# A change to a kernel

A Trainium2 kernel in raw Bass. Each change is traced through the code before it is run; then its result is given, and at the end why.

## The inputs

From the reference program:

~~~python
D_MODEL = 1024
BATCH = 1
SEQ = 256
DEPTH = 1
DEC_BATCH = 8
DEC_SEQ = 16
PAST_LEN = 256
CHUNK = 64
S5_WIDTH = 512
S5_GROUP = 16
S5_GROUPS = S5_WIDTH // S5_GROUP
S5_STATE = 64
RET_HEADS = 4
RET_DK = 128
RET_DV = 256
RET_QK = RET_HEADS * RET_DK
RET_V = RET_HEADS * RET_DV
ROPE_BASE = 10000.0
MOE_GROUPS = 4
MOE_EXPERTS = 8
MOE_TOPK = 2
MOE_FF = 256
EPS = 1e-6
IN_SPLITS = (S5_WIDTH, RET_QK, RET_QK, RET_V, RET_V, D_MODEL, D_MODEL)
IN_WIDTH = S5_WIDTH + 2 * RET_QK + 2 * RET_V + 2 * D_MODEL
kernel_name = 'hybrid_s5_retention_hmoe_stream_step'
~~~

The reference program's inputs, by name, type and shape:

~~~text
x_prompt: float32 [1, 256, 1024]
x_sample: float32 [8, 16, 1024]
state_s5_re: float32 [1, 8, 32, 64]
state_s5_im: float32 [1, 8, 32, 64]
state_ret: float32 [1, 8, 4, 128, 256]
c_prompt: float32 [1, 1024]
c_sample: float32 [8, 1024]
w_ada: float32 [1, 1024, 6144]
b_ada: float32 [1, 6144]
norm1: float32 [1, 1024]
norm2: float32 [1, 1024]
w_in: float32 [1, 1024, 5632]
s5_a_re: float32 [1, 32, 64]
s5_a_im: float32 [1, 32, 64]
s5_log_dt: float32 [1, 32]
s5_b_re: float32 [1, 32, 64, 16]
s5_b_im: float32 [1, 32, 64, 16]
s5_c_re: float32 [1, 32, 16, 64]
s5_c_im: float32 [1, 32, 16, 64]
s5_d: float32 [1, 512]
s5_w_glu: float32 [1, 512, 512]
s5_b_glu: float32 [1, 512]
w_s5_out: float32 [1, 512, 1024]
w_ret_out: float32 [1, 1024, 1024]
w_out: float32 [1, 1024, 1024]
w_rg: float32 [1, 1024, 4]
b_rg: float32 [1, 4]
w_re: float32 [1, 4, 1024, 8]
b_re: float32 [1, 4, 8]
w1: float32 [1, 4, 8, 1024, 256]
w3: float32 [1, 4, 8, 1024, 256]
w2: float32 [1, 4, 8, 256, 1024]
final_norm: float32 [1024]
~~~

## The kernel

This version passes the check below. Parts that the changes do not touch are left out, as marked.

~~~python
import numpy as np
import concourse.bass as bass
from concourse import mybir
from contextlib import ExitStack
D = 1024
SEQ = 256
STREAMS = 8
FRAMES = 16
T = 3
NTOK = T * 128
KD = D // 128
S5W = 512
NST = 16
HEADS = 4
DK = 128
DV = 256
GROUPS = 4
EXPERTS = 8
NEXP = GROUPS * EXPERTS
FF = 256
EPS = 1e-6
NCOND = 1 + STREAMS
# ... lines 23 to 27 left out
META = 4
NO_ROW = 4096
V_DT, V_ARE, V_AIM, V_N1, V_N2, V_D, V_BG, V_BR = 0, 16, 32, 48, 56, 64, 68, 72
V_N = 73
# ... lines 32 to 34 left out
R_N = 872
def shape_constants():
# ... lines 37 to 62 left out
    own = (p // FRAMES)[:, None, None] == np.arange(STREAMS)[None, None]
# ... lines 64 to 70 left out
    rec = np.zeros((128, T, 2, META), np.int32)
# ... lines 72 to 74 left out
    empty = np.zeros((MAXPASS * 128, PAIRS, META), np.int32)
    empty[:, :, 0:2] = NO_ROW
# ... lines 77 to 83 stand in the diff
    with ctx:
# ... lines 85 to 101 stand in the diff
            def __call__(self, *shape, dt=None):
                o = self.next
                self.next += int(np.prod(shape))
                assert self.next <= self.end, (self.next, self.end)
# ... lines 106 to 111 stand in the diff
        vecs = keep(76)
        condT = keep(KD, 32)
        modrow = keep(3, 512)
        scsh = keep(4, KD, NCOND)
        adab = keep(512)
        stat = keep(64)
# ... lines 118 to 124 stand in the diff
        vv = at(B0 + 6144, T, 1024)
        gg = at(B0 + 9216, T, 1024)
        gates = at(B0 + 3072, T, 2048)
        x_in = at(B0 + 6144, T, D)
        bbraw = at(B0 + 9216, 2, NST, 32)
# ... lines 130 to 134 left out
        pw = early(2, NST, 40)
# ... lines 136 to 142 stand in the diff
        m4 = work(4, NTOK)
# ... lines 144 to 147 left out
        ct = work(2, NST, 32)
        h0 = work(2, NST, STREAMS)
# ... lines 150 to 156 stand in the diff
        qx = ret(HEADS, STREAMS, 32)
# ... lines 158 to 173 stand in the diff
        lg = route(T, 36)
# ... lines 175 to 207 left out
        yb = at(B0 + 9216, 2, D)
# ... lines 209 to 214 left out
        ps = [ctx.enter_context(nc.psum_tensor(f"bank{i}", [128, 512], f32)) for i in range(8)]
# ... lines 216 to 218 left out
        full = [sem(f"bank{i}_full") for i in range(8)]
# ... lines 220 to 234 stand in the diff
            def __init__(self, eng, own):
                self.eng, self.own = eng, own
            def __call__(self, ins, ready=None, frees=None):
                if frees is not None:
                    b, n = turns[frees]
                    ins.then_inc(free[b], 1)
                    self.eng.wait_ge(free[b], n)
                    return
                s = S[ready] if ready else self.own
                key = ready or id(s)
                tally[key] = tally.get(key, 0) + 1
                ins.then_inc(s, 1)
                self.eng.wait_ge(s, tally[key])
# ... lines 248 to 250 left out
        def turn(name, bank=None):
            if bank is None:
                bank = (0, 1, 2, 3, 7)[rotating[0] % 5]
                rotating[0] += 1
            if uses[bank]:
                nc.tensor.wait_ge(free[bank], uses[bank])
            uses[bank] += 1
            turns[name] = (bank, uses[bank])
            return ps[bank]
        def filled(ins, name):
            ins.then_inc(full[turns[name][0]], 1)
        def multiplied(eng, name):
            b, n = turns[name]
            eng.wait_ge(full[b], n)
            return ps[b]
        def copied(eng, name):
            b, n = turns[name]
            eng.wait_ge(free[b], n)
        panels = ([("ada", 0, j) for j in range(4)] + [("in", p) for p in range(7)] + [("glu", 0)]
# ... lines 270 to 301 stand in the diff
                transposes(("adaT", m), [(128 * c, 128, 128, modrow[:, m, 128 * c:128 * c + 128]) for c in range(4)])
            def tok_gemm(name, key, t, lhs, kt, width=512, lo=0):
                wv = panel(key, kt, width)
                o = turn(name)
                for k in range(kt):
# ... lines 307 to 331 stand in the diff
                transposes(("BT", a), [(128 * r, 128, 128, at(B0 + 10240 + 512 * r + 128 * a, 128)) for r in range(2)])
# ... lines 333 to 340 left out
            def y_sum(i):
# ... lines 342 to 345 left out
                if i == 0:
                    pe.wait_ge(S["ct_in"], 16)
                mm(ps[4][32 * q:32 * q + 32, 0:NTOK], ct[:, 0, i, :], hri[:, i % 2, 0, :], start=True, stop=False)
                ins = mm(ps[4][32 * q:32 * q + 32, 0:NTOK], ct[:, 1, i, :], hri[:, i % 2, 1, :], start=False, stop=True)
                ins.then_inc(S["y_read"], 1)
            b_transposes(0)
            for j in range(18):
# ... lines 353 to 356 left out
                key = ("in", 1 + j // 3)
# ... lines 358 to 367 left out
            pe.wait_ge(S["rope_done"], 4)
# ... lines 369 to 382 stand in the diff
                filled(mm(o[:, 0:DV], kd[:, 1, :], vv[:, 1, lo:lo + DV], start=False, stop=True), ("kvp", h))
                pe.wait_ge(S["kz_ready"], h + 1)
                for b2 in range(4):
                    o = turn(("kvs", h, b2))
# ... lines 387 to 393 stand in the diff
                filled(mm(o[:, DV:2 * DV], sT[:, h % 2, 256:384], vv[:, 1, lo:lo + DV], start=False, stop=True), ("oA", h))
                o = turn(("oB", h), 6)
# ... lines 396 to 408 stand in the diff
            ada(2)
# ... lines 410 to 433 stand in the diff
                        o = turn((name, v, hf))
                        j = hf if m == 1 else 2 + hf
                        filled(mm(o[:, :], spread[:, j, v, :], modrow[:, m, :], start=True, stop=True), (name, v, hf))
            pe.wait_ge(S["spread_in"], 16)
            gate_rows("g1", 1)
# ... lines 439 to 450 stand in the diff
                transposes(("x2T", k), [(128 * t, 128, 128, gg[:, t, 128 * k:128 * k + 128]) for t in range(T)])
            for k in range(KD):
                copied(pe, ("x2T", k))
            pe.wait_ge(S["wr_in"], 16)
            o = turn("router")
            for k in range(KD):
                ins = mm(o[0:36, 0:NTOK], wr[:, k, :], nT[:, k, :], start=k == 0, stop=k == KD - 1)
# ... lines 458 to 466 left out
            for t in range(T):
                for s in range(t + 1):
                    lhs = const[:, C_UP:C_UP + 128] if s == t else const[:, C_ONE:C_ONE + 128]
                    ins = mm(o[:, NEXP * t:NEXP * t + NEXP], lhs, sel[:, s, :], start=s == 0, stop=s == t)
# ... lines 471 to 506 left out
            def down(t, u):
# ... lines 508 to 512 left out
                for hf in range(2):
                    for k in range(2):
                        for e in range(2):
                            o_ = 1024 * k + 512 * hf
                            ins = mm(ps[5 + hf][64 * e:64 * e + 64, :], hT[:, u, k, 64 * e:64 * e + 64],
# ... lines 518 to 537 left out
            with pe.If(passes > 1):
                with pe.Fori(PAIRS // 2, passes * (PAIRS // 2)) as t:
                    for u in range(2):
                        rows_by_channel(t, u)
                        up(t, u)
                        hidden_by_channel(t, u)
# ... lines 544 to 561 stand in the diff
                if u == 0:
                    sp.wait_ge(S["hf_out"], 16)
                free_place(4 * UP + u * 2 * DOWN, 4 * UP + (u + 1) * 2 * DOWN)
                sp.dma_start(wdown[:, u], A["p_down"][u, :, :, :]).then_inc(S[f"down_in{u}"], 16)
            def load(t, m, u):
                sp.wait_ge(S["h_done"], 2 * t + u - 1)
                sp.dma_start(wup[:, u], A["p_up"][2 * m + u, :, :, :]).then_inc(S[f"up_in{u}"], 16)
                sp.wait_ge(S["y_done"], 2 * t + u - 1)
                sp.dma_start(wdown[:, u], A["p_down"][2 * m + u, :, :, :]).then_inc(S[f"down_in{u}"], 16)
# ... lines 571 to 573 left out
            sp.wait_ge(S["np_ready"], 1)
# ... lines 575 to 580 left out
        def _(act):
# ... lines 582 to 604 stand in the diff
            run(A_(disc[:, 2, :], disc[:, 1, :], ACT.Exp), "disc_exp")
            act.wait_ge(S["ang_ready"], 1)
            run(A_(disc[:, 5, :], disc[:, 4, :], ACT.Sin), "disc_sin")
            run(A_(disc[:, 6, :], disc[:, 4, :], ACT.Sin, scale=0.5), "disc_sin")
            def mod_columns(m):
                o = multiplied(act, ("adaT", m)).rearrange("p (c j s) -> p c j s", c=4, j=4)
                pieces = [(h, v, j) for h, v in {0: [(0, 0), (1, 1)], 1: [(1, 2)], 2: [(0, 3)]}[m] for j in range(2)]
# ... lines 612 to 618 stand in the diff
            def bt_copy(a):
                if a == 0:
                    act.wait_ge(S["zeros_ready"], 1)
# ... lines 622 to 676 left out
            act.wait_ge(S["og_ready"], T * HEADS)
            for p in range(7, 11):
                for t in range(T):
                    o = multiplied(act, ("in", p, t))
                    run(A_(gates[:, t, 512 * (p - 7):512 * (p - 7) + 512], o[:, :], ACT.Sigmoid), frees=("in", p, t))
# ... lines 682 to 688 stand in the diff
                    o = multiplied(act, ("g1", v, hf))
# ... lines 690 to 693 left out
            act.wait_ge(S["x2_ready"], 6)
            for t in range(T):
                run(A_(sq2, x2[:, t, :], ACT.Square, accum_out=stat[:, 24 + t:25 + t]), "n2_ssq")
            for v in range(2):
# ... lines 698 to 703 stand in the diff
                for hf in range(2):
                    o = multiplied(act, ("n2", t, hf))
                    run(cp(gg[:, t, 512 * hf:512 * hf + 512], o[:, :]), frees=("n2", t, hf))
                act.dma_start(n2_d[128 * t:128 * t + 128, :], gg[:, t, :]).then_inc(S["n2_out"], 16)
            act.wait_ge(S["e_in_ready"], 2)
            run(A_(e_out, e_in, ACT.Exp), "e_out_ready")
            act.wait_ge(S["n2_out"], 16 * T)
            act.wait_ge(S["np_ready"], 1)
            passes = act.value_load(npi[0:1, 0:1], min_val=1, max_val=MAXPASS)
            def rows_copy(t, u, first=False):
                i = 2 * t + u
                act.wait_ge(S["tr_done"], i + 1)
                if not first:
                    act.wait_ge(S["h_done"], i - 1)
                for c in range(2):
                    cp(at(B0 + u * 1024 + 512 * c, 512), ps[c][:, :]).then_inc(S["xgT_ready"], 1)
# ... lines 720 to 773 left out
        def _(dve):
# ... lines 775 to 777 left out
            def bc(v, axis, n):
                v = v.unsqueeze(axis)
                shape = list(v.shape)
                shape[axis] = n
                return v.broadcast_to(shape)
# ... lines 783 to 803 left out
            dve.wait_ge(S["disc_sin"], 2)
# ... lines 805 to 817 left out
            run(tt(d_(12), d_(9), are, MUL))
# ... lines 819 to 824 stand in the diff
            run(tt(btmp[:, 1], bbraw[:, 1], fim, MUL))
# ... lines 826 to 829 left out
            dve.wait_ge(S["h0_in"], 16)
            for r in range(2):
# ... lines 832 to 858 stand in the diff
                dve.wait_ge(S["rot_ready"], 2 * (i // 2 + 1))
# ... lines 860 to 890 left out
            dve.wait_ge(S["ret_in"], 16)
# ... lines 892 to 904 left out
            for c in range(4):
# ... lines 906 to 913 stand in the diff
                    multiplied(dve, ("kvs", h - 1, 3))
                for t in range(2):
                    run(ts(kd[:, t, :], qk[:, 1, t, ks], rc[:, R_KD + HEADS * t + h:R_KD + HEADS * t + h + 1], None, MUL), "kd_ready")
# ... lines 917 to 939 stand in the diff
                for t in range(T):
                    name = ("oA", h) if t < 2 else ("oB", h)
                    o = ps[turns[name][0]]
                    g = gg[:, t, DV * h:DV * h + DV]
                    run(stt(g, o[:, DV * (t % 2):DV * (t % 2) + DV], stat[:, 51 + t:52 + t], g, MUL, MUL), "og_ready")
                    if t:
                        run(ts(stat[:, 61:62], o[:, 0:1], 0.0, None, MUL), frees=name)
            dve.wait_ge(S["qx_zero"], 1)
            for h in range(HEADS):
                copied(dve, ("qT", h))
                qs = qT[:, h, SEQ:NTOK].rearrange("p (j r f) -> p j r f", r=2, f=FRAMES)
# ... lines 951 to 976 stand in the diff
                    copied(dve, ("g1", v, hf))
# ... lines 978 to 1082 left out
            for t in range(T):
                dve.wait_ge(S["y3_rstd"], t + 1)
                run(stt(yout[:, t, :], x2[:, t, :], stat[:, 57 + t:58 + t], fnorm, MUL, MUL), "yout_ready")
        @block.gpsimd
        def _(pool):
            run = Own(pool, pool_own)
            tt = nc.gpsimd.tensor_tensor
            def bc(v, axis, n):
                v = v.unsqueeze(axis)
# ... lines 1092 to 1097 stand in the diff
            pool.wait_ge(S["const_in"], 16)
            pool.wait_ge(S["x_ms"], 1)
            run(tt(stat[:, 48:51], stat[:, 4:7], half, ALU.pow), "x_rstd")
            pool.wait_ge(S["rotation_ready"], 1)
# ... lines 1102 to 1124 left out
            pool.wait_ge(S["silu_c"], 1)
# ... lines 1126 to 1137 left out
                        run(tt(dst[r], tmp[:, 0], tmp[:, 1], op), "rot_ready" if i else None)
            copied(pool, ("ada", 0))
# ... lines 1140 to 1171 stand in the diff
                pool.dma_start(x2[:, t, :], A["x"][t, :, :]).then_inc(S["x2_in"], 16)
            pool.dma_start(spread, A["c_spread"]).then_inc(S["spread_in"], 16)
            pool.wait_ge(S["n2_ms"], 1)
            run(tt(stat[:, 54:57], stat[:, 32:35], half, ALU.pow), "n2_rstd")
            pool.dma_start(fnorm, A["final_norm"].partition_broadcast(128)).then_inc(S["fn_in"], 16)
            pool.wait_ge(S["empty_out"], 16)
            pool.wait_ge(S["x2_ready"], 6)
# ... lines 1179 to 1249 left out
def kernel(**inputs):
# ... lines 1251 to 1253 left out
    C = np.ascontiguousarray
    l = 0
    G, P, J = 32, 64, 16
    def rows(w, kt, n):
        return w.reshape(kt, 128, n).transpose(1, 0, 2).reshape(128, kt * n)
    def panels(w, kt, width):
        n = w.shape[1] // width
        return C(w.reshape(kt, 128, n, width).transpose(2, 1, 0, 3).reshape(n, 128, kt * width))
    arrays = {}
    arrays["x"] = C(np.concatenate([g["x_prompt"].reshape(-1, D), g["x_sample"].reshape(-1, D)]).reshape(T, 128, D))
    cond = np.zeros((32, D), np.float32)
# ... lines 1265 to 1271 stand in the diff
    arrays["p_ret"] = panels(g["w_ret_out"][l], KD, 512)
# ... lines 1273 to 1287 left out
    bb = np.zeros((128, 2, NST, 32), np.float32)
    ct = np.zeros((128, 2, NST, 32), np.float32)
# ... lines 1290 to 1297 left out
    h0 = np.stack([g[n][l].reshape(STREAMS, NST, 128).transpose(2, 1, 0) for n in ("state_s5_re", "state_s5_im")], 1)
    arrays["h0"] = C(h0.reshape(128, -1))
    arrays["s0"] = C(g["state_ret"][l].transpose(1, 2, 0, 3))
    wr = np.concatenate([g["w_rg"][l], g["w_re"][l].transpose(1, 0, 2).reshape(D, NEXP)], 1)
# ... lines 1302 to 1310 left out
    A = {}
    for name, a in arrays.items():
        A[name] = nc.dram_tensor(f"in_{name}", a.shape, mybir.dt.from_np(a.dtype), kind="ExternalInput").ap()
    outs = {"o_y": (T, 128, D), "o_s5": (128, 2 * NST * NCOND), "o_retp": (HEADS, DK, DV), "o_rets": (HEADS, DK, STREAMS, DV)}
    for name, shape in outs.items():
        A[name] = nc.dram_tensor(f"out_{name}", shape, mybir.dt.float32, kind="ExternalOutput").ap()
# ... lines 1317 to 1319 left out
    s5 = r["out_o_s5"].reshape(128, 2, NST, NCOND).transpose(1, 3, 2, 0).reshape(2, NCOND, G, P)
# ... lines 1321 to 1324 left out
~~~

## The check

Each version is built for the chip and then run in the instruction-level simulator with its race detector on. The run must end, and the outputs must be finite and agree with the reference within bounds. A version can fail by a data race, a semaphore race, a deadlock, NaN or inf, wrong values, a read of memory that it has not written, or a refusal by the build. The simulator fills memory that was never written with NaN and refuses most reads of bytes that still belong to an earlier tile.

## Change 1, to the kernel above

~~~diff
--- before.py
+++ after.py
@@ -77,7 +77,7 @@
     return {"c_keep": c, "c_spread": spread.reshape(128, -1), "c_ret": r, "c_mask": mask, "c_starts": starts,
             "c_rec": rec.reshape(128, -1), "c_empty": empty.reshape(-1, META)}
 def build(nc, A):
-    f32, i32 = mybir.dt.float32, mybir.dt.int32
+    f32, i32, f32r = mybir.dt.float32, mybir.dt.int32, mybir.dt.float32r
     ALU, ACT, AX = mybir.AluOpType, mybir.ActivationFunctionType, mybir.AxisListType
     MUL, ADD, SUB = ALU.mult, ALU.add, ALU.subtract
     ctx = ExitStack()
@@ -85,17 +85,28 @@
         def sem(name):
             return ctx.enter_context(nc.semaphore(name))
         WORDS = 53200
-        mem = ctx.enter_context(nc.sbuf_tensor("mem", [128, WORDS], f32))
-        def at(off, *shape, dt=None):
-            n = int(np.prod(shape))
-            assert off + n <= WORDS, (off, shape)
-            v = mem[:, off:off + n]
-            if dt is not None:
-                v = v.bitcast(dt)
+        WEIGHTS = 24576
+        base = (nc.sbuf_base + 31) // 32 * 32
+        mem = [ctx.enter_context(nc.sbuf_tensor("weights", [128, WEIGHTS], f32)),
+               ctx.enter_context(nc.sbuf_tensor("working", [128, WORDS - WEIGHTS], f32))]
+        def shaped(v, *shape):
             if len(shape) == 1:
                 return v
             names = " ".join(f"d{i}" for i in range(len(shape)))
             return v.rearrange(f"p ({names}) -> p {names}", **{f"d{i}": s for i, s in enumerate(shape)})
+        def at(off, *shape, dt=None):
+            n = int(np.prod(shape))
+            assert off + n <= WEIGHTS or WEIGHTS <= off and off + n <= WORDS, (off, shape)
+            v = mem[0][:, off:off + n] if off < WEIGHTS else mem[1][:, off - WEIGHTS:off - WEIGHTS + n]
+            if dt is not None:
+                v = v.bitcast(dt)
+            return shaped(v, *shape)
+        def part_at(off, *shape):
+            n = int(np.prod(shape))
+            if (off, n) not in part_tensors:
+                part_tensors[off, n] = nc.alloc_sbuf_tensor_at(f"parts{off}", [128, n], f32r, offset=base + 4 * off)
+            return shaped(part_tensors[off, n][:, :], *shape)
+        part_tensors = {}
         class Region:
             def __init__(self, start, end):
                 self.next, self.end = start, end
@@ -106,6 +117,7 @@
                 return at(o, *shape, dt=dt)
         PANEL, EXPERT, RING = 4096, 6144, 5
         SLOTS = 4 * EXPERT
+        assert SLOTS == WEIGHTS
         UP, DOWN = KD * 2 * FF, 2 * D
         keep = Region(SLOTS, WORDS)
         const = keep(C_N)
@@ -118,7 +130,7 @@
         rec = keep(T, 2, META, dt=i32)
         recf = at(keep.next - T * 2 * META, T, 2, META)
         wr = keep(KD, 36)
-        B0 = keep.next
+        B0 = (keep.next + 7) // 8 * 8
         W0 = B0 + 12288
         nT = at(B0, KD, NTOK)
         qk = at(B0 + 3072, 2, T, 512)
@@ -136,7 +148,8 @@
         ptmp = early(2, NST, 8)
         starts = early(NTOK)
         hfin = early(2, NST, NCOND)
-        work = Region(W0, WORDS)
+        rc = at(WORDS - R_N, R_N)
+        work = Region(W0, WORDS - R_N)
         uT = work(4, NTOK)
         rot = work(2, 2, 2, NTOK)
         rtmp = work(2, NTOK)
@@ -150,7 +163,7 @@
         disc = work(24, NST)
         oT = uT
         W1 = W0 + 1536
-        ret = Region(W1, WORDS)
+        ret = Region(W1, WORDS - R_N)
         qT = ret(HEADS, NTOK)
         kT = ret(HEADS, NTOK)
         rtm = at(ret.next, 4, T, HEADS, 64)
@@ -158,16 +171,19 @@
         sT = ret(2, 512)
         kz = ret(STREAMS, 128)
         kd = ret(2, 128)
-        msk = ret(512)
-        rc = ret(R_N)
-        s0 = ret(2, 4, DV)
+        msk = ret(2, 512)
+        s0a = ret(2, 4, DV)
+        s0 = [s0a[:, 0], s0a[:, 1], at(RING * PANEL + 3072, 4, DV)]
         kvo = ret(DV)
         oj = ret(DV)
+        highT = part_at(RING * PANEL, KD, NTOK)
+        nTlow, oTlow, ogTlow = part_at(B0, KD, NTOK), part_at(W0, 4, NTOK), part_at(W1, KD, NTOK)
         out = Region(W1, WORDS)
         ogT = out(KD, NTOK)
         x2 = out(T, D)
         gte = out(2, D)
         spread = out(4, 2, 128)
+        oThigh = part_at(out.next, 4, NTOK)
         fnorm = at(W1, D)
         route = Region(B0 + 3072, B0 + 6144)
         rtT = route(NTOK)
@@ -220,15 +236,15 @@
         free = [sem(f"bank{i}_free") for i in range(8)]
         act_own, dve_own, pool_own = sem("act_own"), sem("dve_own"), sem("pool_own")
         panel_in = [sem(f"panel_in{i}") for i in range(RING)]
-        names = ("const_in cond_in vecs_in x_in starts_in bb_in ct_in h0_in adab_in adab_later_in wr_in rec_in ret_in mask_in "
-                 "s0_in0 s0_in1 spread_in x2_in fn_in meta_in ys_in0 ys_in1 ys_in2 "
-                 "silu_c x_ssq x_ms x_rstd xn_ready disc_exp expin_ready ang_ready disc_sin rotation_ready zeros_ready "
+        names = ("const_in cond_in vecs_in x_in starts_in bb_in ct_in h0_in adab_in adab_later_in wr_in rec_in ret_in mask_in0 mask_in1 "
+                 "s0_in0 s0_in1 s0_in2 spread_in x2_in fn_in meta_in ys_in0 ys_in1 ys_in2 "
+                 "silu_c x_ssq x_ms x_rstd xn_ready scales1 scales3 prompt_xT prompt_x2T disc_exp expin_ready ang_ready disc_sin rotation_ready zeros_ready "
                  "bbar_ready bt_copied decay_ready rot_ready h_ready y_read h_copied z_ready oT_ready rope_done "
-                 "qx_zero qx_ready kd_ready kz_ready sT_ready kvo_ready s0_new o_ssq o_ms o_rstd og_ready merged x2_ready "
+                 "qx_zero qx_ready kd_ready kz_ready o_ssq o_ms o_rstd og_ready merged x2_ready "
                  "n2_ssq n2_ms n2_rstd xn2_ready scsh2_ready e_in_ready e_out_ready sel_ready rows_ready rec_ready np_col "
-                 "np_ready xg_zero up_in0 up_in1 down_in0 down_in1 gathered0 gathered1 scattered0 scattered1 tr_done "
+                 "np_ready xg_zero w_split nT_split oT_split ogT_split mT_split up_in0 up_in1 down_in0 down_in1 gathered0 gathered1 scattered0 scattered1 tr_done "
                  "xgT_ready h_done silu_ready hs_ready hTp_done hT_ready y_done y_copied gate_copied gidx_copied sidx_copied x3_ready y3_ssq y3_ms "
-                 "y3_rstd yout_ready hf_out kv_out s0_out n2_out empty_out recs_out y_out").split()
+                 "y3_rstd yout_ready hf_out kv_out s0_out0 s0_out1 s0_out2 n2_out empty_out recs_out y_out").split()
         S = {n: sem(n) for n in names}
         tally = {}
         class Own:
@@ -270,32 +286,50 @@
                   + [("ada", m, j) for m in (1, 2) for j in range(4)] + [("in", p) for p in range(7, 11)]
                   + [("s5", 0)] + [("ret", h) for h in range(2)] + [("out", h) for h in range(2)])
         panel_at = {p: i for i, p in enumerate(panels)}
+        LATE = panels.index(("in", 7))
+        late = panels[LATE:]
+        place = [i % RING if i < LATE else (i - LATE) % 3 for i in range(len(panels))]
+        arrival = [place[:i].count(place[i]) + 1 for i in range(len(panels))]
         last_turn = {}
         src = {"ada": A["p_ada"], "in": A["p_in"], "glu": A["p_glu"], "s5": A["p_s5"], "ret": A["p_ret"], "out": A["p_out"]}
         def panel(key, kt, width):
-            return at((panel_at[key] % RING) * PANEL, kt, width)
+            return at(place[panel_at[key]] * PANEL, kt, width)
+        def panel_high(key, kt, width):
+            return part_at((3 + late.index(key) % 2) * PANEL, kt, width)
+        def panel_low(key, kt, width):
+            return part_at(place[panel_at[key]] * PANEL, kt, width)
         def panel_arrived(eng, key):
             i = panel_at[key]
-            eng.wait_ge(panel_in[i % RING], 16 * (i // RING + 1))
+            eng.wait_ge(panel_in[place[i]], 16 * arrival[i])
+        def last_users(i, words=None):
+            lo, hi = words or (place[i] * PANEL, (place[i] + 1) * PANEL)
+            found = {}
+            for j in range(i):
+                own = [place[j]] + ([3 + (j - LATE) % 2] if j >= LATE else [])
+                for q in own:
+                    if q * PANEL < hi and (q + 1) * PANEL > lo:
+                        found[q] = j
+            return sorted(set(found.values()))
         block = ctx.enter_context(nc.Block())
         ident = const[:, C_ID:C_ID + 128]
         @block.tensor
         def _(pe):
             mm = nc.tensor.matmul
-            def transposes(name, pieces):
-                o = turn(name)
+            def transposes(name, pieces, bank=None):
+                o = turn(name, bank)
                 for off, n, m, piece in pieces:
                     ins = nc.tensor.transpose(o[0:n, off:off + m], piece, ident[0:m, 0:m])
                 filled(ins, name)
             def ada(m):
-                for j in range(4):
-                    panel_arrived(pe, ("ada", m, j))
-                    last_turn["ada", m, j] = ("ada", m)
                 o = turn(("ada", m))
                 for k in range(KD):
+                    key = ("ada", m, k // 2)
+                    if k % 2 == 0:
+                        panel_arrived(pe, key)
+                        last_turn[key] = ("ada", m)
                     for j in range(4):
-                        ins = mm(o[32 * j:32 * j + 32, :], condT[:, k, :], panel(("ada", m, j), KD, 512)[:, k, :],
-                                 start=k == 0, stop=k == KD - 1)
+                        ins = mm(o[32 * j:32 * j + 32, :], condT[:, k, :],
+                                 panel(key, 2, 2048)[:, k % 2, 512 * j:512 * j + 512], start=k == 0, stop=k == KD - 1)
                 filled(ins, ("ada", m))
             def adaT(m):
                 copied(pe, ("ada", m))
@@ -307,25 +341,43 @@
                     ins = mm(o[:, :], lhs[:, k, 128 * t:128 * t + 128], wv[:, k, lo:lo + 512], start=k == 0, stop=k == kt - 1)
                 filled(ins, name)
                 last_turn[key] = name
-            def chan_gemm(name, key, c, rhs, kt):
+            def split_gemm(name, key, t, high, low, kt, width=512, lo=0, ready=None):
+                whi, wlo = panel_high(key, kt, width), panel_low(key, kt, width)
+                pe.wait_ge(S["w_split"], late.index(key) + 1)
+                o = turn(name)
+                for k in range(kt):
+                    if ready and k % 2 == 0:
+                        pe.wait_ge(S[ready], k // 2 + 1)
+                    for n, (x, w) in enumerate(((high, whi), (high, wlo), (low, whi))):
+                        ins = mm(o[:, :], x[:, k, 128 * t:128 * t + 128], w[:, k, lo:lo + 512],
+                                 start=k == 0 and n == 0, stop=k == kt - 1 and n == 2)
+                filled(ins, name)
+                last_turn[key] = name
+            def chan_gemm(name, key, c, rhs, kt, of=None):
                 wv = panel(key, kt, 512)
                 o = turn(name)
                 for k in range(kt):
+                    if of:
+                        copied(pe, (of, k))
                     ins = mm(o[:, 0:NTOK], wv[:, k, 128 * c:128 * c + 128], rhs[:, k, :], start=k == 0, stop=k == kt - 1)
                 filled(ins, name)
                 last_turn[key] = name
+            def x_transposes(k, bank=None):
+                transposes(("xT", k), [(128 * t, 128, 128, x_in[:, t, 128 * k:128 * k + 128]) for t in range(T)], bank)
+            pe.wait_ge(S["const_in"], 16)
+            pe.wait_ge(S["xn_ready"], T)
+            for k in range(3):
+                x_transposes(k, 4 + k)
+            for k in range(3, 6):
+                x_transposes(k)
             pe.wait_ge(S["silu_c"], 1)
             ada(0)
-            pe.wait_ge(S["const_in"], 16)
             adaT(0)
-            pe.wait_ge(S["xn_ready"], T)
-            for k in range(KD):
-                transposes(("xT", k), [(128 * t, 128, 128, x_in[:, t, 128 * k:128 * k + 128]) for t in range(T)])
-            for k in range(KD):
-                copied(pe, ("xT", k))
+            for k in range(6, KD):
+                x_transposes(k)
             panel_arrived(pe, ("in", 0))
             for c in range(4):
-                chan_gemm(("u", c), ("in", 0), c, nT, KD)
+                chan_gemm(("u", c), ("in", 0), c, nT, KD, "xT" if c == 0 else None)
             def b_transposes(a):
                 if a == 0:
                     pe.wait_ge(S["bbar_ready"], 2)
@@ -369,14 +421,15 @@
             for r, n in ((0, "qT"), (1, "kT")):
                 for h in range(HEADS):
                     transposes((n, h), [(128 * t, 128, 128, qk[:, r, t, 128 * h:128 * h + 128]) for t in range(T)])
-            def head(h):
-                lo = DV * h
+            def scores(h):
                 copied(pe, ("qT", h))
                 copied(pe, ("kT", h))
                 o = turn(("s", h))
                 mm(o[:, 0:256], kT[:, h, 0:128], qT[:, h, 0:256], start=True, stop=True)
                 mm(o[:, 256:384], kT[:, h, 128:256], qT[:, h, 128:256], start=True, stop=True)
                 filled(mm(o[:, 384:512], kT[:, h, 256:384], qT[:, h, 256:384], start=True, stop=True), ("s", h))
+            def head(h):
+                lo = DV * h
                 pe.wait_ge(S["kd_ready"], 2 * (h + 1))
                 o = turn(("kvp", h))
                 mm(o[:, 0:DV], kd[:, 0, :], vv[:, 0, lo:lo + DV], start=True, stop=False)
@@ -387,7 +440,9 @@
                     for r in range(2):
                         ins = mm(o[:, DV * r:DV * r + DV], kz[:, 2 * b2 + r, :], vv[:, 2, lo:lo + DV], start=True, stop=True)
                     filled(ins, ("kvs", h, b2))
-                pe.wait_ge(S["sT_ready"], h + 1)
+                if h + 1 < HEADS:
+                    scores(h + 1)
+                copied(pe, ("s", h))
                 o = turn(("oA", h), 5)
                 mm(o[:, 0:DV], sT[:, h % 2, 0:128], vv[:, 0, lo:lo + DV], start=True, stop=True)
                 mm(o[:, DV:2 * DV], sT[:, h % 2, 128:256], vv[:, 0, lo:lo + DV], start=True, stop=False)
@@ -396,13 +451,15 @@
                 mm(o[:, 0:DV], sT[:, h % 2, 384:512], vv[:, 2, lo:lo + DV], start=True, stop=False, skip_group_check=True)
                 pe.wait_ge(S["qx_ready"], 2 * HEADS)
                 for half in range(2):
-                    pe.wait_ge(S[f"s0_in{half}"], 16 * (h + 1))
+                    n = 2 * h + half
+                    pe.wait_ge(S[f"s0_in{n % 3}"], 16 * (n // 3 + 1))
                     for b in range(4):
                         b8 = 4 * half + b
                         j = 32 * (b8 // 2)
-                        ins = mm(o[j:j + 32, 0:DV], qx[:, h, b8, :], s0[:, half, b, :], start=False, stop=b8 == 7,
+                        ins = mm(o[j:j + 32, 0:DV], qx[:, h, b8, :], s0[n % 3][:, b, :], start=False, stop=b8 == 7,
                                  skip_group_check=True)
                 filled(ins, ("oB", h))
+            scores(0)
             head(0)
             adaT(1)
             head(1)
@@ -410,24 +467,20 @@
             head(2)
             adaT(2)
             head(3)
+            pe.wait_ge(S["nT_split"], 1)
             for p in range(7, 11):
-                panel_arrived(pe, ("in", p))
                 for t in range(T):
-                    tok_gemm(("in", p, t), ("in", p), t, nT, KD)
+                    split_gemm(("in", p, t), ("in", p), t, highT, nTlow, KD)
             pe.wait_ge(S["og_ready"], T * HEADS)
             for k in range(KD):
                 transposes(("ogT", k), [(128 * t, 128, 128, gg[:, t, 128 * k:128 * k + 128]) for t in range(T)])
-            panel_arrived(pe, ("s5", 0))
-            pe.wait_ge(S["oT_ready"], 4)
+            pe.wait_ge(S["oT_split"], 1)
             for hf in range(2):
                 for t in range(T):
-                    tok_gemm(("ya", hf, t), ("s5", 0), t, oT, 4, 1024, 512 * hf)
-            for k in range(KD):
-                copied(pe, ("ogT", k))
+                    split_gemm(("ya", hf, t), ("s5", 0), t, oThigh, oTlow, 4, 1024, 512 * hf)
             for hf in range(2):
-                panel_arrived(pe, ("ret", hf))
                 for t in range(T):
-                    tok_gemm(("yb", hf, t), ("ret", hf), t, ogT, KD)
+                    split_gemm(("yb", hf, t), ("ret", hf), t, highT, ogTlow, KD, ready="ogT_split")
             def gate_rows(name, m):
                 for v in range(2):
                     for hf in range(2):
@@ -439,12 +492,9 @@
             pe.wait_ge(S["merged"], 6)
             for k in range(KD):
                 transposes(("mT", k), [(128 * t, 128, 128, gates[:, t, 128 * k:128 * k + 128]) for t in range(T)])
-            for k in range(KD):
-                copied(pe, ("mT", k))
             for hf in range(2):
-                panel_arrived(pe, ("out", hf))
                 for t in range(T):
-                    tok_gemm(("wo", hf, t), ("out", hf), t, nT, KD)
+                    split_gemm(("wo", hf, t), ("out", hf), t, highT, nTlow, KD, ready="mT_split")
             gate_rows("g2", 2)
             pe.wait_ge(S["xn2_ready"], T)
             for k in range(KD):
@@ -544,18 +594,21 @@
                         down(t, u)
         @block.sync
         def _(sp):
+            for t in range(T):
+                sp.dma_start(x_in[:, t, :], A["x"][t, :, :]).then_inc(S["x_in"], 16)
             for i, key in enumerate(panels):
-                if i >= RING:
-                    multiplied(sp, last_turn[panels[i - RING]])
+                if key == ("ada", 2, 2):
+                    sp.wait_ge(S["s0_in0"], 16 * 2)
+                if key == ("in", 8):
+                    sp.wait_ge(S["s0_in1"], 16 * 3)
+                for j in last_users(i):
+                    multiplied(sp, last_turn[panels[j]])
                 n = 2048 if key[0] == "glu" else PANEL
                 d = src[key[0]][4 * key[1] + key[2] if key[0] == "ada" else key[1], :, :]
-                sp.dma_start(mem[:, (i % RING) * PANEL:(i % RING) * PANEL + n], d).then_inc(panel_in[i % RING], 16)
-            placed = set()
+                sp.dma_start(at(place[i] * PANEL, n), d).then_inc(panel_in[place[i]], 16)
             def free_place(lo, hi):
-                for i in range(len(panels) - RING, len(panels)):
-                    if (i % RING) * PANEL < hi and (i % RING + 1) * PANEL > lo and i not in placed:
-                        multiplied(sp, last_turn[panels[i]])
-                        placed.add(i)
+                for j in last_users(len(panels), (lo, hi)):
+                    multiplied(sp, last_turn[panels[j]])
             for u in range(2):
                 free_place(u * 2 * UP, (u + 1) * 2 * UP)
                 sp.dma_start(wup[:, u], A["p_up"][u, :, :, :]).then_inc(S[f"up_in{u}"], 16)
@@ -582,23 +635,22 @@
             run = Own(act, act_own)
             A_ = nc.scalar.activation
             cp = nc.scalar.copy
+            act.dma_start(vecs[:, 0:V_N], A["vecs"]).then_inc(S["vecs_in"], 16)
             act.dma_start(condraw, A["condT"]).then_inc(S["cond_in"], 16)
-            for t in range(T):
-                act.dma_start(x_in[:, t, :], A["x"][t, :, :]).then_inc(S["x_in"], 16)
-            act.dma_start(vecs[:, 0:V_N], A["vecs"]).then_inc(S["vecs_in"], 16)
             act.dma_start(const, A["c_keep"]).then_inc(S["const_in"], 16)
             act.dma_start(adab, A["b_ada"][0, :, :]).then_inc(S["adab_in"], 16)
-            act.dma_start(bbraw, A["bb"]).then_inc(S["bb_in"], 16)
-            act.dma_start(starts, A["c_starts"]).then_inc(S["starts_in"], 16)
-            act.dma_start(ct, A["ct"]).then_inc(S["ct_in"], 16)
-            act.dma_start(h0, A["h0"]).then_inc(S["h0_in"], 16)
-            act.dma_start(wr, A["w_router"]).then_inc(S["wr_in"], 16)
-            act.dma_start(rec, A["c_rec"]).then_inc(S["rec_in"], 16)
             act.wait_ge(S["cond_in"], 16)
             run(A_(condT, condraw, ACT.Silu), "silu_c")
             act.wait_ge(S["x_in"], 16 * T)
             for t in range(T):
                 run(A_(sqj, x_in[:, t, :], ACT.Square, accum_out=stat[:, t:t + 1]), "x_ssq")
+            act.dma_start(bbraw, A["bb"]).then_inc(S["bb_in"], 16)
+            act.dma_start(starts, A["c_starts"]).then_inc(S["starts_in"], 16)
+            act.dma_start(h0, A["h0"]).then_inc(S["h0_in"], 16)
+            act.dma_start(ct, A["ct"]).then_inc(S["ct_in"], 16)
+            act.dma_start(wr, A["w_router"]).then_inc(S["wr_in"], 16)
+            act.dma_start(rec, A["c_rec"]).then_inc(S["rec_in"], 16)
+            act.dma_start(rc, A["c_ret"]).then_inc(S["ret_in"], 16)
             act.wait_ge(S["vecs_in"], 16)
             run(A_(disc[:, 0, :], vecs[:, V_DT:V_DT + NST], ACT.Exp), "disc_exp")
             act.wait_ge(S["expin_ready"], 1)
@@ -612,7 +664,14 @@
                 for n, (half, vec, j) in enumerate(pieces):
                     run(cp(scsh[:, vec, 4 * j:4 * j + 4, :], o[:, :, 2 * half + j, 0:NCOND]),
                         frees=("adaT", m) if n == len(pieces) - 1 else None)
+            def modulate(name, sc, sh):
+                act.wait_ge(S[f"scales{sc}"], 1)
+                for k in range(KD):
+                    o = multiplied(act, (name, k))
+                    run(A_(nT[:, k, 0:SEQ], o[:, 0:SEQ], ACT.Identity, scale=scsh[:, sc, k, 0:1], bias=scsh[:, sh, k, 0:1]),
+                        f"prompt_{name}")
             mod_columns(0)
+            modulate("xT", 1, 0)
             for c in range(4):
                 o = multiplied(act, ("u", c))
                 run(cp(uT[:, c, :], o[:, 0:NTOK]), frees=("u", c))
@@ -682,7 +741,8 @@
             for k in range(KD):
                 o = multiplied(act, ("ogT", k))
                 run(cp(ogT[:, k, :], o[:, 0:NTOK]), frees=("ogT", k))
-            act.wait_ge(S["s0_out"], 16 * 2 * HEADS)
+            for r, n in enumerate((3, 3, 2)):
+                act.wait_ge(S[f"s0_out{r}"], 16 * n)
             act.wait_ge(S["kv_out"], 16 * HEADS)
             for v in range(2):
                 for hf in range(2):
@@ -698,6 +758,7 @@
                 for hf in range(2):
                     o = multiplied(act, ("g2", v, hf))
                     run(cp(gte[:, v, 512 * hf:512 * hf + 512], o[:, :]), frees=("g2", v, hf))
+            modulate("x2T", 3, 2)
             o = multiplied(act, "router")
             run(A_(rtT[0:36, :], o[0:36, 0:NTOK], ACT.Identity, bias=vecs[0:36, V_BR:V_BR + 1]), frees="router")
             for t in range(T):
@@ -819,6 +880,27 @@
             run(tt(d_(13), d_(8), aim, MUL))
             run(tt(d_(12), d_(12), d_(13), SUB))
             run(tt(d_(12), d_(12), d_(10), MUL))
+            def mod_rows(m):
+                o = multiplied(dve, ("ada", m))
+                if m == 0:
+                    dve.wait_ge(S["adab_in"], 16)
+                else:
+                    dve.wait_ge(S["adab_later_in"], 16 * m)
+                run(tt(modrow[:, m, :], o[:, :], adab, ADD), frees=("ada", m))
+            def scales(vec, norm, m):
+                copied(dve, ("adaT", m))
+                run(stt(scsh[:, vec], scsh[:, vec], 1.0, bc(vecs[:, norm:norm + KD], 2, NCOND), ADD, MUL), f"scales{vec}")
+            def modulate(name, sc, sh):
+                for k in range(KD):
+                    o = multiplied(dve, (name, k))
+                    dve.wait_ge(S[f"prompt_{name}"], k + 1)
+                    smp = nT[:, k, SEQ:NTOK].rearrange("p (b f) -> p b f", f=FRAMES)
+                    run(tt(smp, o[:, SEQ:NTOK].rearrange("p (b f) -> p b f", f=FRAMES),
+                           bc(scsh[:, sc, k, 1:NCOND], 2, FRAMES), MUL))
+                    run(tt(smp, smp, bc(scsh[:, sh, k, 1:NCOND], 2, FRAMES), ADD), frees=(name, k))
+            mod_rows(0)
+            scales(1, V_N1, 0)
+            modulate("xT", 1, 0)
             fre, fim = bc(d_(11), 2, 32), bc(d_(12), 2, 32)
             dve.wait_ge(S["bb_in"], 16)
             run(tt(btmp[:, 0], bbraw[:, 0], fre, MUL))
@@ -832,27 +914,6 @@
                 run(tt(h0[:, r], h0[:, r], bc(d_(2), 2, STREAMS), MUL))
             dve.wait_ge(S["ct_in"], 16)
             run(ts(ct[:, 1], ct[:, 1], -1.0, None, MUL))
-            def mod_rows(m):
-                o = multiplied(dve, ("ada", m))
-                if m == 0:
-                    dve.wait_ge(S["adab_in"], 16)
-                else:
-                    dve.wait_ge(S["adab_later_in"], 16 * m)
-                run(tt(modrow[:, m, :], o[:, :], adab, ADD), frees=("ada", m))
-            def scales(vec, norm, m):
-                copied(dve, ("adaT", m))
-                run(stt(scsh[:, vec], scsh[:, vec], 1.0, bc(vecs[:, norm:norm + KD], 2, NCOND), ADD, MUL))
-            def modulate(name, sc, sh):
-                for k in range(KD):
-                    o = multiplied(dve, (name, k))
-                    run(ts(nT[:, k, 0:SEQ], o[:, 0:SEQ], scsh[:, sc, k, 0:1], scsh[:, sh, k, 0:1], MUL, ADD))
-                    smp = nT[:, k, SEQ:NTOK].rearrange("p (b f) -> p b f", f=FRAMES)
-                    run(tt(smp, o[:, SEQ:NTOK].rearrange("p (b f) -> p b f", f=FRAMES),
-                           bc(scsh[:, sc, k, 1:NCOND], 2, FRAMES), MUL))
-                    run(tt(smp, smp, bc(scsh[:, sh, k, 1:NCOND], 2, FRAMES), ADD), frees=(name, k))
-            mod_rows(0)
-            scales(1, V_N1, 0)
-            modulate("xT", 1, 0)
             def state_tile(i):
                 tre, tim = rot[:, (i // 2) % 2, 0, i % 2, :], rot[:, (i // 2) % 2, 1, i % 2, :]
                 m = [m4[:, n, :] for n in range(4)]
@@ -906,8 +967,15 @@
                 copied(dve, ("glu", c))
                 run(tt(oT[:, c, :], uT[:, c, :], zT[:, c, :], MUL), "oT_ready")
             mod_rows(1)
-            def retention(h):
-                lg_ = float(np.log(1.0 - 2.0 ** (-5.0 - h)))
+            def split(v, high, low, ready):
+                run(nc.vector.tensor_copy(high, v))
+                run(tt(low, v, high, SUB), ready)
+            def split_panel(n):
+                panel_arrived(dve, late[n])
+                for j in last_users(LATE + n, ((3 + n % 2) * PANEL, (4 + n % 2) * PANEL)):
+                    multiplied(dve, last_turn[panels[j]])
+                split(panel(late[n], PANEL, 1), panel_high(late[n], PANEL, 1), panel_low(late[n], PANEL, 1), "w_split")
+            def keys_and_scores(h):
                 ks = slice(128 * h, 128 * h + 128)
                 if h:
                     multiplied(dve, ("kvp", h - 1))
@@ -917,23 +985,24 @@
                 run(tt(kz, bc(qk[:, 1, 2, ks], 1, STREAMS),
                        bc(rc[:, R_ZM + STREAMS * h:R_ZM + STREAMS * h + STREAMS], 2, 128), MUL), "kz_ready")
                 o = multiplied(dve, ("s", h))
-                dve.wait_ge(S["mask_in"], 16 * (h + 1))
+                dve.wait_ge(S[f"mask_in{h % 2}"], 16 * (h // 2 + 1))
                 if h >= 2:
                     multiplied(dve, ("oB", h - 2))
-                run(tt(sT[:, h % 2, :], o[:, :], msk, MUL), "sT_ready")
-                run(ts(stat[:, 61:62], o[:, 0:1], 0.0, None, MUL), frees=("s", h))
+                run(tt(sT[:, h % 2, :], o[:, :], msk[:, h % 2, :], MUL), frees=("s", h))
+            def retention(h):
+                lg_ = float(np.log(1.0 - 2.0 ** (-5.0 - h)))
                 o = multiplied(dve, ("kvp", h))
                 if h:
                     dve.wait_ge(S["kv_out"], 16 * h)
-                run(nc.vector.tensor_copy(kvo, o[:, 0:DV]), "kvo_ready")
-                run(ts(stat[:, 61:62], o[:, 0:1], 0.0, None, MUL), frees=("kvp", h))
+                run(nc.vector.tensor_copy(kvo, o[:, 0:DV]), frees=("kvp", h))
+                if h + 1 < HEADS:
+                    keys_and_scores(h + 1)
                 multiplied(dve, ("oB", h))
                 for b2 in range(4):
                     o = multiplied(dve, ("kvs", h, b2))
-                    st = s0[:, b2 // 2, 2 * (b2 % 2):2 * (b2 % 2) + 2, :]
+                    st = s0[(2 * h + b2 // 2) % 3][:, 2 * (b2 % 2):2 * (b2 % 2) + 2, :]
                     run(stt(st, st, float(np.exp(lg_ * FRAMES)), o.rearrange("p (b d) -> p b d", b=2), MUL, ADD),
-                        "s0_new")
-                    run(ts(stat[:, 61:62], o[:, 0:1], 0.0, None, MUL), frees=("kvs", h, b2))
+                        frees=("kvs", h, b2))
                 dve.wait_ge(S["o_ssq"], T * (h + 1))
                 run(ts(stat[:, 28:31], stat[:, 8 + T * h:11 + T * h], 1.0 / DV, EPS, MUL, ADD), "o_ms")
                 dve.wait_ge(S["o_rstd"], h + 1)
@@ -951,26 +1020,52 @@
                 xi = bc(rc[:, R_XI + FRAMES * h:R_XI + FRAMES * h + FRAMES], 1, 4)
                 for r in range(2):
                     run(tt(qx[:, h, r::2, FRAMES * r:FRAMES * r + FRAMES], qs[:, :, r, :], xi, MUL), "qx_ready")
+            keys_and_scores(0)
             retention(0)
             retention(1)
+            multiplied(dve, ("glu", 3))
+            dve.wait_ge(S["hf_out"], 16)
+            split(nT, highT, nTlow, "nT_split")
             mod_rows(2)
             retention(2)
+            split_panel(0)
             retention(3)
+            split_panel(1)
             scales(3, V_N2, 2)
+            for r, n in enumerate((3, 3, 2)):
+                dve.wait_ge(S[f"s0_out{r}"], 16 * n)
+            dve.wait_ge(S["kv_out"], 16 * HEADS)
+            split(oT, oThigh, oTlow, "oT_split")
+            for n in range(2, 5):
+                split_panel(n)
+            multiplied(dve, ("in", 10, T - 1))
+            for k in range(0, KD, 2):
+                copied(dve, ("ogT", k))
+                copied(dve, ("ogT", k + 1))
+                split(ogT[:, k:k + 2, :], highT[:, k:k + 2, :], ogTlow[:, k:k + 2, :], "ogT_split")
             for hf in range(2):
                 for t in range(T):
+                    if (hf, t) == (0, 2):
+                        split_panel(5)
                     o = multiplied(dve, ("ya", hf, t))
                     copied(dve, ("in", 7 + hf, t))
                     ga = gates[:, t, 512 * hf:512 * hf + 512]
                     run(tt(ga, ga, o[:, :], MUL), frees=("ya", hf, t))
             for hf in range(2):
                 for t in range(T):
+                    if t == 0:
+                        split_panel(6 + hf)
                     o = multiplied(dve, ("yb", hf, t))
                     copied(dve, ("in", 9 + hf, t))
                     ga = gates[:, t, 512 * hf:512 * hf + 512]
                     gb = gates[:, t, 1024 + 512 * hf:1536 + 512 * hf]
                     run(tt(gb, gb, o[:, :], MUL), frees=("yb", hf, t))
                     run(tt(ga, ga, gb, ADD), "merged")
+            for k in range(0, KD, 2):
+                copied(dve, ("mT", k))
+                copied(dve, ("mT", k + 1))
+                split(nT[:, k:k + 2, :], highT[:, k:k + 2, :], nTlow[:, k:k + 2, :], "mT_split")
+            split_panel(8)
             dve.wait_ge(S["x2_in"], 16 * T)
             for v in range(2):
                 for hf in range(2):
@@ -1092,6 +1187,7 @@
                 shape = list(v.shape)
                 shape[axis] = n
                 return v.broadcast_to(shape)
+            pool.wait_ge(S["x_in"], 16 * T)
             pool.dma_start(meta_d, A["c_empty"]).then_inc(S["empty_out"], 16)
             run(nc.gpsimd.memset(btp, 0.0), "zeros_ready")
             half = const[:, C_HALF:C_HALF + 3]
@@ -1140,32 +1236,38 @@
             pool.dma_start(adab, A["b_ada"][1, :, :]).then_inc(S["adab_later_in"], 16)
             copied(pool, ("y", 3))
             pool.wait_ge(S["h_copied"], 2 * NST)
-            pool.dma_start(rc, A["c_ret"]).then_inc(S["ret_in"], 16)
+            for h in range(2):
+                pool.dma_start(msk[:, h, :], A["c_mask"][h, :, :]).then_inc(S[f"mask_in{h}"], 16)
+            def states_in(n):
+                pool.dma_start(s0[n % 3], A["s0"][n // 2, :, 4 * (n % 2):4 * (n % 2) + 4, :]).then_inc(S[f"s0_in{n % 3}"], 16)
+            states_in(0)
+            states_in(1)
+            pool.wait_ge(S["hf_out"], 16)
+            states_in(2)
+            pool.wait_ge(S["rope_done"], 4)
+            run(nc.gpsimd.memset(qx, 0.0), "qx_zero")
             pool.wait_ge(S["adab_later_in"], 16)
             copied(pool, ("ada", 1))
             pool.dma_start(adab, A["b_ada"][2, :, :]).then_inc(S["adab_later_in"], 16)
-            for hf in range(2):
-                pool.dma_start(s0[:, hf], A["s0"][0, :, 4 * hf:4 * hf + 4, :]).then_inc(S[f"s0_in{hf}"], 16)
-            pool.wait_ge(S["rope_done"], 4)
-            run(nc.gpsimd.memset(qx, 0.0), "qx_zero")
-            pool.dma_start(msk, A["c_mask"][0, :, :]).then_inc(S["mask_in"], 16)
             for h in range(HEADS):
-                pool.wait_ge(S["kvo_ready"], h + 1)
-                if h + 1 < HEADS:
-                    pool.dma_start(msk, A["c_mask"][h + 1, :, :]).then_inc(S["mask_in"], 16)
+                copied(pool, ("kvp", h))
+                if h + 2 < HEADS:
+                    copied(pool, ("s", h))
+                    pool.dma_start(msk[:, h % 2, :], A["c_mask"][h + 2, :, :]).then_inc(S[f"mask_in{h % 2}"], 16)
                 pool.dma_start(A["o_retp"][h, :, :], kvo).then_inc(S["kv_out"], 16)
-                for hf in range(2):
-                    pool.wait_ge(S["s0_new"], 4 * h + 2 * hf + 2)
-                    pool.dma_start(A["o_rets"][h, :, 4 * hf:4 * hf + 4, :], s0[:, hf]).then_inc(S["s0_out"], 16)
-                for hf in range(2):
-                    if h + 1 < HEADS:
-                        pool.wait_ge(S["s0_out"], 16 * (2 * h + 2))
-                        pool.dma_start(s0[:, hf], A["s0"][h + 1, :, 4 * hf:4 * hf + 4, :]).then_inc(S[f"s0_in{hf}"], 16)
+                for n in (2 * h, 2 * h + 1):
+                    copied(pool, ("kvs", h, 2 * (n % 2) + 1))
+                    pool.dma_start(A["o_rets"][h, :, 4 * (n % 2):4 * (n % 2) + 4, :], s0[n % 3]).then_inc(S[f"s0_out{n % 3}"], 16)
+                for n in (2 * h + 3, 2 * h + 4):
+                    if n < 2 * HEADS:
+                        pool.wait_ge(S[f"s0_out{n % 3}"], 16 * (n // 3))
+                        states_in(n)
                 pool.wait_ge(S["o_ms"], h + 1)
                 if h:
                     pool.wait_ge(S["og_ready"], T * h)
                 run(tt(stat[:, 51:54], stat[:, 28:31], half, ALU.pow), "o_rstd")
-            pool.wait_ge(S["s0_out"], 16 * 2 * HEADS)
+            for r, n in enumerate((3, 3, 2)):
+                pool.wait_ge(S[f"s0_out{r}"], 16 * n)
             pool.wait_ge(S["kv_out"], 16 * HEADS)
             pool.wait_ge(S["og_ready"], T * HEADS)
             for t in range(T):
@@ -1265,7 +1367,7 @@
     cond[0] = g["c_prompt"][0]
     cond[1:NCOND] = g["c_sample"]
     arrays["condT"] = C(cond.T.reshape(KD, 128, 32).transpose(1, 0, 2).reshape(128, -1))
-    arrays["p_ada"] = panels(g["w_ada"][l], KD, 512)
+    arrays["p_ada"] = C(g["w_ada"][l].reshape(4, 2, 128, 3, 2048).transpose(3, 0, 2, 1, 4).reshape(12, 128, -1))
     arrays["p_in"] = panels(g["w_in"][l], KD, 512)
     arrays["p_glu"] = panels(g["s5_w_glu"][l], 4, 512)
     arrays["p_s5"] = panels(g["w_s5_out"][l], 4, 1024)
~~~

### Trace

1. The hunks, in order.
- `f32r` is added. `mem` becomes two tensors, split at word 24576. `at` asserts on that seam, and `part_at` lays float32r tensors at `base + 4 * off`.
- `B0` is rounded to 8 words. `rc` moves to the top 872 words, and `work` and `ret` end below it. `msk` is doubled. `s0` becomes three slots, the third at 20480+3072.
- `highT`, the three in-place low views and `oThigh` are added. Semaphores are renamed and added.
- Panels get `place`, `arrival`, `last_users` and float32r high and low views.
- PE: `ada` runs by k, `split_gemm` is new, x transposes use banks 4 to 6, and `scores(h+1)` moves inside `head(h)`.
- SP: loads x, with two extra waits and a new `free_place`.
- ACT: DMA order changes and it modulates the prompt half.
- DVE: splits are added, `keys_and_scores` is separated and the dummy PSUM frees for `s`, `kvp` and `kvs` are dropped.
- Pool: mask and state streaming are reworked. Host: `p_ada` layout changes.

2. Addresses. `weights` takes 24576 words, and 98304 bytes is a multiple of 32, so `working` follows directly and `base + 4*off` names the same bytes in both. The total stays 53200 words, 212800 bytes. `B0` is a multiple of 8, and so are W0 = B0+12288 and W1 = W0+1536. `ret` sums to 1536+1536+1024+1024+1024+256+1024+2048+256+256 = 9984 words. `oThigh` spans W1+9216 to W1+10752, and `part_at` has no bound check. Apart from `const`, `keep` takes 76+256+1536+288+512+64+24+288 = 3044. The `ret` assertion needs C_N ≤ 900, while `oThigh` needs C_N ≤ about 1004. A build that passes the assertion therefore also fits `oThigh`. C_N itself is left out.

3. The `p_ada` layout. The reshape `(4,2,128,3,2048)` transposed by `(3,0,2,1,4)` gives block 4m+j, holding k = 2j and 2j+1 for columns 2048m onward. PE reads `panel(key, 2, 2048)[:, k % 2, 512*j:...]` with key k//2. For k=5 that is block 2, row half 1. The four outputs stand in separate quadrants of one bank, so each has its own `first_mm` zero region, as the Trainium skill's PSUM page gives it. Values agree.

4. The opening. xT0..2 use banks 4, 5, 6; xT3..5 use 0, 1, 2; ada0 is bank 3, adaT0 bank 7, xT6 bank 0, xT7 bank 1. Can it lock? xT6 waits for xT3 to be freed. DVE frees it after `mod_rows(0)` and `scales(1)`, which of PE's work need only ada0 and adaT0, both issued earlier. ACT modulates after `scales1`. Do ACT and DVE read one bank together? DVE waits `prompt_xT >= k+1` before reading bank k, and ACT is then on another bank. PE's `copied(pe, (of, k))` covers both halves, since DVE frees only after ACT's part. Closed.

5. Panel ring. Indices: ada0 0-3, in0..6 4-10, glu 11, ada1 12-15, ada2 16-19, in7..10 20-23, s5 24, ret 25-26, out 27-28. Low places from 20 on: 0,1,2,0,1,2,0,1,2; high places: 3,4,3,4,3,4,3,4,3. Split 0 writes place 3 after panel 18's user `("ada",2)`. Split 2 overwrites place 3 after `("in",7,2)`. Split 4 waits `("in",9,2)`. Split 6 waits ya(1,2), and split 8 waits yb(1,2). Low place 0 is reloaded by 23 after in7 finished, and by 26 after in10. `arrival` for 23 counts five ring users, then 20, then itself. Each load increments by 16 only after an earlier use is complete. Closed.

6. Does a split wait on something DVE itself holds up? Split 5 sits before ya(0,2) is consumed and needs in10 finished, already awaited. Split 6 comes after all ya. Split 7 comes at hf=1 and waits yb(0,2), consumed. Split 8 follows `mT_split`, with yb(1,2) consumed. Splits 2 to 4 need in7..in9, whose banks ACT frees after `og_ready` = 12, reached in `retention(3)`. No cycle.

7. Retention banks, calling rotating banks a..e: s0 a, kvp0 b, kvs0 c,d,e,a, s1 b, adaT1 c, kvp1 d, kvs1 e,a,b,c, s2 d, ada2 e, kvp2 a, kvs2 b,c,d,e, s3 a. s1 needs kvp0 freed, which `retention(0)` does before `keys_and_scores(1)`. kvs(2,3) needs ada2 freed, which `mod_rows(2)` does before `retention(2)`. `kd` and `kz` are overwritten only after `multiplied` of kvp(h) and kvs(h,3). `sT[h%2]` waits oB(h-2).

8. State slots. n = 2h+half, slot n%3. After h=0 pool loads n=3,4 on s0_out0, s0_out1 ≥ 16; after h=1, n=5,6 on ≥ 16 and ≥ 32; after h=2, n=7 on s0_out1 ≥ 32. Final counts 3, 3, 2 match `(3, 3, 2)`. PE waits s0_in(n%3) ≥ 16(n//3+1): n=7 gives 48, three loads. SP's gate at ada(2,2) wants s0_in0 ≥ 32, i.e. n=3, which depends on `retention(0)` only. The gate at in8 wants n=7, after `retention(2)`, before split 1. No cycle.

9. Third slot and `highT` lie in 20480..24576. Pool waits `hf_out` before `states_in(2)`, and DVE waits glu3 and `hf_out` before the nT split. That wait suggests the early buffers are there, but their definition is left out. For wdown[1] at 20480, `free_place` finds no place, since (4+1)*4096 is not above 20480. Could it overwrite `highT` under the last GEMM? Just before, SP's `free_place(8192, 16384)` waits panel 28's `("wo",1,2)`, the last reader. State DMAs out were awaited by DVE before `oT_split`. Closed.

10. In-place splits. `split` writes high, waits on it, then writes v-high over v with identical addresses. The full-match overlap is elementwise. ogT parts wait for in10 (the last `highT` read) and for ACT's copies. mT parts follow yb(1,2). PE waits `ogT_split` or `mT_split` k//2+1. Three products restore near-fp32 accuracy; both matmul operands are float32r written by DVE as float32r. The Trainium skill does not say which engine writes the build accepts for float32r matmul operands.

11. Earlier mask DMAs. `msk` now spans W1+6400..7424 and is filled before `rope_done`; `rtm` ends at W1+6144. The work buffers beneath are partly left out; pool still waits y3 and `h_copied`. Mask h+2 follows `copied("s",h)`. `qx` is still zeroed after rope. `rc` is disjoint from `work` by assertion.

12. Weighing. No certain fault emerges. The riskiest new access is wdown[1] over `highT`, closed by SP's preceding `multiplied` on `("wo",1,2)`. Remaining doubt lies in left-out work buffers under `msk` and in float32r acceptance. The change should pass.

Verdict before the run: it passes the check (chance of passing: 77 in 100).

### Result

The version passed the check.

## Why change 1 passed

A near version was refused by the build:

~~~text
AssertionError: SBUF tensor parts20480_49 offset=98401 not aligned to 32
  line 1419, in kernel: build(nc, A)
  line 179, in build: highT = part_at(RING * PANEL, KD, NTOK)
  line 107, in part_at: part_tensors[off, n] = nc.alloc_sbuf_tensor_at(f"parts{off}", [128, n], f32r, offset=base + 4 * off)
~~~

From that version to this one:

~~~diff
--- before.py
+++ after.py
@@ -87,5 +87,5 @@
         WORDS = 53200
         WEIGHTS = 24576
-        base = nc.sbuf_base
+        base = (nc.sbuf_base + 31) // 32 * 32
         mem = [ctx.enter_context(nc.sbuf_tensor("weights", [128, WEIGHTS], f32)),
                ctx.enter_context(nc.sbuf_tensor("working", [128, WORDS - WEIGHTS], f32))]
@@ -131,5 +131,5 @@
         recf = at(keep.next - T * 2 * META, T, 2, META)
         wr = keep(KD, 36)
-        B0 = keep.next
+        B0 = (keep.next + 7) // 8 * 8
         W0 = B0 + 12288
         nT = at(B0, KD, NTOK)
~~~

The rule comes from the message: a tensor placed by `alloc_sbuf_tensor_at`, as called here, must start at a multiple of 32 bytes.

The easiest place to break was `part_at`, which lays float32r names over existing words at `base + 4 * off`. The near version used `base = nc.sbuf_base`. Its message gives 98401 for `RING * PANEL` = 20480 words, or 81920 bytes, so `nc.sbuf_base` was 16481, one byte past a multiple of 32. The line `base = (nc.sbuf_base + 31) // 32 * 32` makes it 16512, and `highT` starts at 98432, a multiple of 32. It likely also matches where `weights` itself was placed; without the assertion the aliases would have missed by 31 bytes (not run).

Views at `B0`, `W0` and `W1` need the second line, `B0 = (keep.next + 7) // 8 * 8`: eight words are 32 bytes, and 12288, 1536 and 9216 are multiples of 8. Whether `keep.next` needed the rounding depends on `C_N`, which is left out, and no run isolates this line.

On timing, reuse of the aliased bytes is held by `last_users` with `multiplied`, by the `w_split` and other split waits, and by SP's wait for `("wo", 1, 2)` before `wdown[1]` is loaded.

On a chip. No chip run of this version is shown, and a pass in the simulator leaves that open.

The trace in hindsight. The forecast was right. Steps 5, 9 and 10 carry it for reuse of the panel places and `highT`. Step 2 carries it for addresses, but only in part: it found `B0`, `W0` and `W1` multiples of 8 and took `base + 4*off` as matching, without asking what alignment the call demands or why `base` is rounded.

Step 5 is false in "counts five ring users": place 0 has four before panel 20, namely 0, 5, 10 and 15; with 20 and panel 23 itself, `arrival` is 6.

Steps 9 and 11 rested partly on left-out buffer definitions, and step 10 left float32r acceptance open. The pass settles both for the build and the simulator only.

To carry over. When a change lays a second tensor over existing SBUF by explicit byte offset, compute the start in bytes from the real allocator base, and check both the builder's 32-byte rule and that the base equals where the first tensor was placed.
